# A change to a kernel

A Trainium2 kernel in raw Bass. Each change is traced through the code before it is run; then its result is given, and at the end why.

## The inputs

From the reference program:

~~~python
D_MODEL = 1024
BATCH = 1
SEQ = 512
DEPTH = 1
MEM_LEN = 256
ATT_W = D_MODEL // 2
ATT_HD = 64
ATT_HEADS = ATT_W // ATT_HD
DILATED = ((128, 1), (512, 4), (2048, 16))
BLK = 128
ML_W = D_MODEL // 2
ML_HEADS = 4
ML_HD = ML_W // ML_HEADS
CHUNK = 128
CONV_K = 4
MIX_W = ATT_W + ML_W
SPLITS = [ATT_W, 2 * ATT_W, 3 * ATT_W, 3 * ATT_W + 2 * ML_W, 3 * ATT_W + 3 * ML_W, 3 * ATT_W + 4 * ML_W]
W_IN = 3 * ATT_W + 4 * ML_W + 2 * ML_HEADS
XA_HEADS = 4
XA_HD = D_MODEL // XA_HEADS
D_FF = ((8 * D_MODEL // 3 + 255) // 256) * 256
REL_BUCKETS = 32
REL_MAX_DIST = 2048
ALPHA = (2 * DEPTH) ** 0.25
BETA = (8 * DEPTH) ** -0.25
LN_EPS = 1e-5
NEG = -1e30
kernel_name = 'hymba_dilated_mlstm_macaron_deepnorm'
_drawn_inputs = setup_inputs
def setup_inputs(seed: int = 0) -> dict:
    key = jax.random.key(seed)
    ks = jax.random.split(key, 20)
    f32 = jnp.float32
    nrm = lambda k, shape, scale: jax.random.normal(k, shape, f32) * scale
    return {
        'x': nrm(ks[0], (BATCH, SEQ, D_MODEL), 1.0),
        'mem': nrm(ks[1], (BATCH, MEM_LEN, D_MODEL), 1.0),
        'rel_bias': nrm(ks[2], (REL_BUCKETS, ATT_HEADS), 0.1),
        'ln_g': 1.0 + nrm(ks[3], (DEPTH, 4, D_MODEL), 0.02),
        'ln_b': nrm(ks[4], (DEPTH, 4, D_MODEL), 0.02),
        'ffn_w_gate': nrm(ks[5], (DEPTH, 2, D_MODEL, D_FF), D_MODEL ** -0.5),
        'ffn_w_up': nrm(ks[6], (DEPTH, 2, D_MODEL, D_FF), D_MODEL ** -0.5),
        'ffn_w_down': nrm(ks[7], (DEPTH, 2, D_FF, D_MODEL), BETA * D_FF ** -0.5),
        'w_in': nrm(ks[8], (DEPTH, D_MODEL, W_IN), D_MODEL ** -0.5),
        'conv_w': nrm(ks[9], (DEPTH, CONV_K, 2 * ML_W), CONV_K ** -0.5),
        'conv_b': nrm(ks[10], (DEPTH, 2 * ML_W), 0.02),
        'ig_bias': nrm(ks[11], (DEPTH, ML_HEADS), 0.1),
        'fg_bias': jnp.linspace(3.0, 6.0, ML_HEADS, dtype=f32)[None] + nrm(ks[12], (DEPTH, ML_HEADS), 0.1),
        'ml_norm_g': 1.0 + nrm(ks[13], (DEPTH, ML_W), 0.02),
        'w_out': nrm(ks[14], (DEPTH, MIX_W, D_MODEL), BETA * MIX_W ** -0.5),
        'xq_w': nrm(ks[15], (DEPTH, D_MODEL, D_MODEL), D_MODEL ** -0.5),
        'xkv_w': nrm(ks[16], (DEPTH, D_MODEL, 2 * D_MODEL), D_MODEL ** -0.5),
        'xo_w': nrm(ks[17], (DEPTH, D_MODEL, D_MODEL), BETA * D_MODEL ** -0.5),
    }
def setup_inputs(seed=0):
    import zlib
    import numpy as np
    out = dict(_drawn_inputs(seed))
    spreads = {}
    factors = {'rel_bias': 8.0, 'conv_b': 8.0, 'ig_bias': 8.0, 'ml_norm_g': 8.0}
    for name, (base, spread) in spreads.items():
        noise = np.random.default_rng([zlib.crc32(name.encode()), seed]).standard_normal(out[name].shape)
        drawn = base * np.exp(spread * noise) if base else spread * noise
        out[name] = __import__('jax').numpy.asarray(drawn.astype(out[name].dtype))
    for name, factor in factors.items():
        out[name] = (out[name] * factor).astype(out[name].dtype)
    return out
~~~

## The kernel

This version passes the check below. Parts that the changes do not touch are left out, as marked.

~~~python
import math
from contextlib import ExitStack
import concourse.bass as bass
from concourse import mybir
F32 = mybir.dt.float32
F32R = mybir.dt.float32r
ALU = mybir.AluOpType
ACT = mybir.ActivationFunctionType
AXX = mybir.AxisListType.X
P = 128
LN_EPS = 1e-5
MAX_F32 = 3.4e38
ALPHA = 2 ** 0.25
RAW = 3
SPL = 6
# ... lines 16 to 20 left out
def lin(const, per, i):
    return const if i is None else const + i * per
class Steps:
    def __init__(self, eng, sem):
        self.eng, self.sem, self.base, self.k = eng, sem, 0, 0
# ... lines 26 to 37 left out
def macaron_layer(nc, x, mem_cols, ln_g, ln_b, units, gate_cols, ig_bias, fg_bias, ml_g,
                  bias_by_key, lnm, conv_cols, g_rows, out):
    S, D = x.shape[1], x.shape[2]
    KT = D // P
    NB = S // P
    MB = mem_cols.shape[2] // P
    FT = FFN_TILES
    AH = bias_by_key.shape[0]
    AW = D // 2
    HD = AW // AH
    PAIRS = AH // 2
# ... lines 49 to 56 left out
    assert (S, D, MB, MW // MH, KT, HD, CK) == (512, 1024, 2, P, 8, 64, 4)
    assert FT % 3 == 1 and (FT - TAIL) % SPL == 0 and SPL == 2 * RAW
    U_F1 = KT - 4
    U_VA = U_F1 + 3 * FT
    U_QK = U_VA + 4
    U_C0 = U_QK + 2 * PAIRS
    U_VM = U_C0 + 2
    U_C1 = U_VM + 4
    U_OM = U_C1 + 2
    U_C2 = U_OM + 4
    U_XK = U_C2 + 4
    U_WO = U_XK + KT
    U_XV = U_WO + KT
    U_XQ = U_XV + KT
    U_XO = U_XQ + KT
    U_F2 = U_XO + KT
# ... lines 73 to 79 stand in the diff
    U_CONV = [U_C0, U_C0 + 1, U_C1, U_C1 + 1, U_C2, U_C2 + 1, U_C2 + 2, U_C2 + 3]
    G_QK = NB
    G_C0 = G_QK + 2 * PAIRS
    G_VM = G_C0 + 2
    G_C1 = G_VM + NB
    G_OM = G_C1 + 2
    G_C2 = G_OM + NB
    G_CONV = [G_C0, G_C0 + 1, G_C1, G_C1 + 1, G_C2, G_C2 + 1, G_C2 + 2, G_C2 + 3]
    def evacuated(g):
        return g + 1 if g < G_QK else g + 1 - 2 * PAIRS
    ctx = ExitStack()
    with ctx:
        KB = 1024
        start = -(-nc.sbuf_base // 64) * 64
# ... lines 94 to 107 left out
        whi = [sb(f"whi{s}", [P, D], F32R) for s in range(SPL)]
        wlo = [sb(f"wlo{s}", [P, D], F32R) for s in range(SPL)]
        raw = [sb(f"raw{s}", [P, D]) for s in range(RAW)]
# ... lines 111 to 140 left out
        vs = [at(f"vs{j}", [P, AH, 2 * HD], (hs_at if j < 2 else ar_at) + 4 * j * KB, F32R) for j in range(NB)]
# ... lines 142 to 163 left out
        qs = [[at(f"qs{s}_{e}", [P, S], heads_at[s][e], F32R) for e in range(2)] for s in range(2)]
# ... lines 165 to 181 left out
        kml = at("kml", [P, KT, MB * P], ar + 48 * KB, F32R)
        xph = [at(f"xph{s}", [P, MB, S], ar + (56 + 4 * s) * KB, F32R) for s in range(2)]
        xpl = [at(f"xpl{s}", [P, MB, S], ar + (67 + 21 * s) * KB, F32R) for s in range(2)]
        xp = [at(f"xp{s}", [P, MB * P], ar + (64 + s) * KB) for s in range(3)]
        vmh = at("vmh", [P, MB, D], ar + 72 * KB, F32R)
        vml = at("vml", [P, MB, D], hs_at + 16 * KB, F32R)
        qxh = [at(f"qxh{s}", [P, S], ar + (80 + 2 * s) * KB, F32R) for s in range(4)]
        qxl = [at(f"qxl{s}", [P, S], ar + (40 + 2 * s) * KB, F32R) for s in range(4)]
        squares = [at(f"squares{n}", [P, D], ar + (64 if n < 2 else 32) * KB) for n in range(4)]
        centered = [at(f"centered{n}", [P, D], ar + (68 if n < 2 else 36) * KB) for n in range(4)]
        cursor[0] += 185 * KB // 2
        assert cursor[0] <= start + size, (cursor[0], start + size)
        ps = [ctx.enter_context(nc.psum_tensor(f"ps{b}", [P, 512], F32)) for b in range(8)]
        def sem(name):
# ... lines 196 to 203 stand in the diff
        gb_in = sem("gb_in")
        wb_ready = sem("wb_ready")
# ... lines 206 to 211 stand in the diff
        hhi_done = sem("hhi_done")
        hlo_done = sem("hlo_done")
        wg_hi_done = sem("wg_hi_done")
        wg_done = sem("wg_done")
        eg_ready = sem("eg_ready")
        h_done = sem("h_done")
        grp_done = sem("grp_done")
        acc_done = sem("acc_done")
        mean_done = sem("mean_done")
        rstd_done = sem("rstd_done")
        ln_done = sem("ln_done")
        out_ready = sem("out_ready")
        xtr_done = sem("xtr_done")
        xhi_done = sem("xhi_done")
# ... lines 226 to 228 left out
        head_hi_done = sem("head_hi_done")
        head_lo_done = sem("head_lo_done")
# ... lines 231 to 262 left out
        st_done = sem("st_done")
# ... lines 264 to 285 left out
        a_step = sem("a_step")
        v_step = sem("v_step")
        def transposed(n):
            i = n % NB
            p = ps[2 + n % 2][:, 0:(i + 1) * P]
            return p if i < 2 else p.rearrange("p (j c) -> p j c", c=P)
        def prob_blocks(pa, pb, i):
            if i < 2:
                return pa[:, i * P:(2 * i + 1) * P]
            return pb[:, 0:i + 1, (i - 2) * P:(i - 1) * P]
        block = ctx.enter_context(nc.Block())
        @block.sync
        def _(sp):
            def load(c, i=None):
                if i is not None or c >= RAW:
# ... lines 301 to 309 stand in the diff
                    load(c, i)
            for b in range(NB):
                for h in range(2):
                    c = slice(h * 512, h * 512 + 512)
                    sp.wait_ge(out_ready, 2 * b + h + 1)
                    sp.dma_start(out[0, b * P:(b + 1) * P, c], xn[:, b, c]).then_inc(row_out, 16)
            sp.wait_ge(row_out, 16 * 2 * NB)
        @block.gpsimd
        def _(pool):
            nc.gpsimd.memset(ident[:, :], 0.0).then_inc(pool_step, 1)
            pool.wait_ge(pool_step, 1)
            nc.gpsimd.affine_select(out=ident[:, :], in_=ident[:, :], compare_op=ALU.not_equal, fill=1.0,
                                    base=0, pattern=[[-1, P]], channel_multiplier=1).then_inc(pool_ok, 1)
            nc.gpsimd.memset(wg[:, :, :].bitcast(F32), 0.0).then_inc(pool_ok, 1)
            pool.wait_ge(lo_done, KT - 2)
# ... lines 325 to 339 left out
            for s in range(2):
                for e in range(2):
                    other = slice(HD - e * HD, P - e * HD)
# ... lines 343 to 379 left out
        def _(pe):
            mm = nc.tensor.matmul
            def need(u, i=None):
                pe.wait_ge(lo_done, lin(u + 1, SPL, i))
# ... lines 384 to 387 left out
            def cols_part(u, dst, xh, xl, k0, k1, rows=slice(None), used=True):
                s = u % SPL
                for k in range(k0, k1):
                    last = three(dst, whi[s][:, k * P:(k + 1) * P], wlo[s][:, k * P:(k + 1) * P],
# ... lines 392 to 395 left out
                pe.wait_ge(ln_done, NB * (n - 1) + b + 1)
                for k in range(KT):
                    last = nc.tensor.transpose(ps[2 * b + k // 4][:, (k % 4) * P:(k % 4 + 1) * P],
                                               xn[:, b, k * P:(k + 1) * P], ident[:, :])
                last.then_inc(xtr_done, 1)
            def ffn_up(n):
                u0, xh, xl = U_FFN[n], xth[3 * n], xtl[3 * n]
                def tile(f, i=None):
                    bank = 2 * (f % 3)
                    if i is not None or n or f >= 3:
                        pe.wait_ge(h_done, lin(FT * n + f - 2, 3, i))
                    need(u0 + 2 * f, i)
                    cols_part(u0 + 2 * f, ps[bank][:, :], xh, xl, 0, KT)
                    need(u0 + 2 * f + 1, i)
# ... lines 410 to 419 stand in the diff
                        mm(ps[u][:, :], whi[0][:, cols[u]], xl[:, 0, :], start=False, stop=False)
                    need(0)
                    for u in range(4):
                        last = mm(ps[u][:, :], wlo[0][:, cols[u]], xh[:, 0, :], start=False, stop=False)
                    last.then_inc(unit_used, 1)
                    for k in range(1, KT):
                        need(k)
                        for u in range(4):
                            cols = slice(u * P, (u + 1) * P)
                            last = three(ps[u][:, :], whi[k % SPL][:, cols], wlo[k % SPL][:, cols],
                                         xh[:, k, :], xl[:, k, :], False, k == KT - 1)
                        last.then_inc(unit_used, 1)
                else:
                    pe.wait_ge(xlo_done, NB * 2 + 2)
# ... lines 434 to 449 left out
            def product(n, k, b, start, stop, halves=(0, 1)):
                u0, nk, h0 = DOWN[n]
                u, s = u0 + k, (h0 + k) % SPL
                for half in halves:
                    c = slice(half * 512, half * 512 + 512)
                    last = three(ps[2 * b + half][:, :], hhi[s][:, b * P:(b + 1) * P],
                                 hlo[s][:, b * P:(b + 1) * P], whi[u % SPL][:, c], wlo[u % SPL][:, c],
                                 start, stop)
                return last
            def need_both(n, k, i=None):
                need(DOWN[n][0] + k, i)
                pe.wait_ge(hlo_done, lin(DOWN[n][2] + k + 1, SPL, i))
# ... lines 462 to 468 left out
            def down(n, order, first):
# ... lines 470 to 488 left out
                for b in range(NB):
                    for half in range(2):
                        end = b == NB - 1 and half == 1
                        for k in range(nk - TAIL, nk):
                            if b == 0 and half == 0:
                                need_both(n, k)
                            last = product(n, k, b, False, k == nk - 1, (half,))
                            if end:
                                last.then_inc(unit_used, 1)
                        if not end:
# ... lines 499 to 501 left out
            def rows_block(u0, b, dst, xh, xl):
                for t in range(4):
# ... lines 504 to 506 left out
                    for kk in range(2):
                        k = 2 * t + kk
                        last = three(dst, xh[:, k, b * P:(b + 1) * P], xl[:, k, b * P:(b + 1) * P],
                                     whi[s][:, kk * 512:(kk + 1) * 512], wlo[s][:, kk * 512:(kk + 1) * 512],
# ... lines 511 to 533 left out
            def bank_free(g):
                p, t = divmod(g - 2 - G_QK, 2)
                if g < G_QK + 2:
                    pe.wait_ge(v_lo_done, NB)
                elif p < PAIRS:
                    pe.wait_ge(head_hi_done, 6 * p + (2, 6)[t])
                    pe.wait_ge(head_lo_done, 4 * p + (2, 4)[t])
# ... lines 541 to 547 left out
            project(U_QK, G_QK)
            project(U_QK + 1, G_QK + 1)
# ... lines 550 to 556 left out
            def logits(n):
                h, i = divmod(n, NB)
                p, e = divmod(h, 2)
                if i == 0:
                    pe.wait_ge(head_hi_done, 6 * p + 4 + 2 * e)
                    pe.wait_ge(head_lo_done, 4 * p + 3 + e)
# ... lines 563 to 569 left out
                q = qs[p % 2][e][:, i * P:w]
# ... lines 571 to 615 left out
            project(U_QK + 2, G_QK + 2, 0, 2 * LEAD)
            for n in range(NA):
# ... lines 618 to 621 left out
                if n + LEAD < NA:
                    project(U_QK + 2 + t, G_QK + 2 + t, 2 * k, 2 * k + 2)
                else:
                    rows_group(U_VM, G_VM, n + LEAD - NA)
            for b in range(LEAD, NB):
                attention(NA + b - LEAD)
                rows_group(U_VM, G_VM, b)
            attention(NA + 2)
            def kq(h, j):
                s = NB * h + j
                if j == 0:
                    pe.wait_ge(conv_out, 2 * h + 2)
                if s < 2:
                    pe.wait_ge(lg_done, NA)
                else:
                    pe.wait_ge(st_done, s - 1)
# ... lines 638 to 644 stand in the diff
                    pe.wait_ge(att_out, AH)
                else:
# ... lines 647 to 652 stand in the diff
                                  vx[:, j, h, :], start=j == 0, stop=j == i)
                last.then_inc(mpv_done, 1)
            def mem_key(t):
                if t == 0:
                    pe.wait_ge(pj_ev, evacuated(G_C2 + 3))
                elif t >= 2:
                    pe.wait_ge(xk_ev, t - 1)
                need(U_XK + t)
                for half in range(2):
                    if t == 0:
                        pe.wait_ge(mlo_done, half + 1)
                    cols_part(U_XK + t, ps[6 + t % 2][:, 0:MB * P], mth, mtl, 4 * half, 4 * half + 4)
            for h in range(MH):
                kq(h, 0)
# ... lines 667 to 669 left out
                elif h == 1:
                    project(U_C2, G_C2)
                elif h == 3:
# ... lines 673 to 678 left out
                elif h == 1:
                    project(U_C2 + 1, G_C2 + 1)
                elif h == 3:
# ... lines 682 to 686 left out
                elif h == 1:
                    project(U_C2 + 2, G_C2 + 2)
                    project(U_C2 + 3, G_C2 + 3)
                elif h == 2:
# ... lines 691 to 696 left out
            def first(b):
                if b == 3:
                    pe.wait_ge(xk_ev, KT)
                elif b == 0:
                    pe.wait_ge(st_done, NB * MH)
                elif b == 2:
# ... lines 703 to 708 left out
            for k in range(KT):
# ... lines 710 to 713 left out
                for b in range(MB):
                    for half in range(2):
                        c = slice(half * 512, half * 512 + 512)
                        last = three(ps[2 * b + half][:, :], mth[:, k, b * P:(b + 1) * P],
                                     mtl[:, k, b * P:(b + 1) * P], whi[u % SPL][:, c], wlo[u % SPL][:, c],
# ... lines 719 to 729 left out
            for n in range(NX + 4):
# ... lines 731 to 741 left out
                elif n == NX - NB:
# ... lines 743 to 776 left out
                elif n < NX:
# ... lines 778 to 782 left out
                elif n == NX:
                    pe.wait_ge(xe_done, NX)
                    open_block(2, 0, 0, 2)
                elif n == NX + 1:
# ... lines 787 to 791 left out
        def _(act):
            step = Steps(act, a_step)
            def fn(*a, **k):
                return nc.scalar.activation(*a, **k)
            def split(c, i=None):
                if c >= U_END:
                    return
                act.wait_ge(raw_in[c % RAW], lin(16 * (c // RAW + 1), 16 * SPL // RAW, i))
                if i is not None or c >= SPL:
                    act.wait_ge(unit_used, lin(c - SPL + 1, SPL, i))
                fn(whi[c % SPL][:, :], raw[c % RAW][:, :], ACT.Copy).then_inc(hi_done, 1)
            def split_act(n, k, src, i=None):
                u0, nk, h0 = DOWN[n]
                if i is not None or k >= SPL:
                    act.wait_ge(unit_used, lin(u0 + k - SPL + 1, SPL, i))
                fn(hhi[(h0 + k) % SPL][:, :], src, ACT.Copy).then_inc(hhi_done, 1)
            def x_hi(n, b):
                act.wait_ge(xtr_done, NB * (n - 1) + b + 1)
                for h in range(2):
                    fn(xth[n][:, 4 * h:4 * h + 4, b * P:(b + 1) * P],
                       ps[2 * b + h][:, :].rearrange("p (k c) -> p k c", k=4), ACT.Copy).then_inc(xhi_done, 1)
            def inv_std(n, b):
                act.wait_ge(mean_done, NB * n + b + 1)
                step.link(fn(squares[n][:, :], xn[:, b, :], ACT.Square, bias=nmean[:, b:b + 1],
                             accum_out=sqsum[:, b:b + 1]))
                step.link(fn(rstd[:, b:b + 1], sqsum[:, b:b + 1], ACT.Ln, scale=1.0 / D, bias=eps_col[:, 0:1]))
                fn(rstd[:, b:b + 1], rstd[:, b:b + 1], ACT.Exp, scale=-0.5).then_inc(rstd_done, 1)
# ... lines 819 to 822 left out
            def split_h(n, k, i=None):
                act.wait_ge(h_done, lin(FT * n + k + 1, SPL, i))
                split_act(3 * n, k, h_tile(n, k, i), i)
            def split_mt(n, k):
                if n == 1 and k < PAIRS:
                    act.wait_ge(att_out, 2 * k + 2)
                else:
                    act.wait_ge(mt_ev, k + 1 - PAIRS if n == 1 else MH + k + 1)
                split_act(n, k, mt[n][:, k * S:(k + 1) * S])
            def ffn_up(n):
                u0 = U_FFN[n]
                act.preload_act_table_set("exp_and_others")
                def tile(f, i=None):
                    split(u0 + 2 * f + AHEAD, i)
                    act.wait_ge(unit_used, lin(u0 + 2 * f + 1, SPL, i) if n or f >= 2 or i is not None else KT)
                    if i is not None or n or f >= 3:
                        act.wait_ge(h_done, lin(FT * n + f - 2, 3, i))
                    fn(eg[n][f % 3][:, :], ps[2 * (f % 3)][:, :], ACT.Tanh, scale=0.5).then_inc(eg_ready, 1)
# ... lines 841 to 843 left out
                if n == 0:
                    act.wait_ge(small_in, 16 * SMALL)
                    act.wait_ge(pool_ok, 2)
                    fn(wg[:, :, 0:GW], wg_raw[:, :, :], ACT.Copy).then_inc(wg_hi_done, 1)
# ... lines 848 to 870 left out
            def tail(n):
                ut = DOWN[n][0] + DOWN[n][1] - TAIL
                split(ut + AHEAD)
                inv_std(n, 0)
                split(ut + AHEAD + 1)
                inv_std(n, 1)
                if n < 3:
                    x_hi(n + 1, 0)
                inv_std(n, 2)
                if n < 3:
                    x_hi(n + 1, 1)
                split(ut + AHEAD + 2)
                split(ut + AHEAD + 3)
                inv_std(n, 3)
# ... lines 885 to 901 stand in the diff
            ffn_down(0)
            def evacuate(g, dst, ready, value, func=ACT.Copy, scale=1.0, bank=None):
                act.wait_ge(ready, value)
                src = ps[6 + g % 2 if bank is None else bank][:, :]
                if len(dst.shape) == 3:
                    src = src.rearrange("p (h c) -> p h c", h=dst.shape[1])
                fn(dst, src, func, scale=scale).then_inc(pj_ev, 1)
            def va_block(b):
                ready = (grp_done, b + 1) if b < 3 else (unit_used, U_VA + 4)
                evacuate(b, vs[b][:, :, 0:HD], *ready, bank=2 * b)
            split(U_VA + 4)
            va_block(0)
            split(U_VA + 5)
            va_block(1)
# ... lines 916 to 921 left out
            fn(r_f[:, :], ps[1][32:GW, :], ACT.Copy).then_inc(f_ready, 1)
            fn(r_e[:, :], ps[1][96:64 + GW, :], ACT.Copy).then_inc(f_ready, 1)
            fn(r_a[:, :], ps[1][64:64 + MH, :], ACT.Copy).then_inc(f_ready, 1)
            def half(e):
                return slice(e * HD, e * HD + HD)
            def q_hi(p):
                act.wait_ge(unit_used, U_QK + 2 * p + 1)
                for e in range(2):
                    fn(qs[p % 2][e][half(e), :], ps[6 + G_QK % 2][half(e), :], ACT.Copy, scale=HD ** -0.5)\
                        .then_inc(head_hi_done, 1)
            def k_hi(p, e):
                act.wait_ge(unit_used, U_QK + 2 * p + 2)
                for d in (e, 1 - e):
                    fn(kh[p % 2][e][half(d), :], ps[7 - G_QK % 2][half(e), :], ACT.Copy).then_inc(head_hi_done, 1)
# ... lines 936 to 939 left out
            def conv_tanh(t):
                act.wait_ge(conv_y, t + 1)
                fn(craw[t % 2][:, CK - 1:], cy[t % 2][:, :], ACT.Tanh, scale=0.5).then_inc(conv_tanh_done, 1)
# ... lines 943 to 945 left out
            step.link(fn(r_e[:, :], r_e[:, :], ACT.Exp, scale=-1.0))
            fn(r_e[:, :], r_e[:, :], ACT.Ln, bias=1.0).then_inc(flog_done, 1)
            k_hi(0, 0)
            k_hi(0, 1)
            act.preload_act_table_set("exp_and_others")
            def exp_min():
                act.wait_ge(gcol_ready, 1)
                act.wait_ge(acol_done, 1)
                fn(emin[:, :, :], ps[5][:, 16:32].rearrange("p (b c) -> p b c", b=NB), ACT.Exp)\
                    .then_inc(emin_done, 1)
            def probs(n):
                w = (n % NB + 1) * P
                act.wait_ge(lg_done, n + 1)
                fn(lg[n % 3][:, 0:w], lg[n % 3][:, 0:w], ACT.Exp, bias=nmax[:, n:n + 1], scale=-1.0,
                   accum_out=rsum[:, n:n + 1]).then_inc(p_done, 1)
            def p_hi(n):
# ... lines 962 to 965 left out
                fn(prob_blocks(pah, pbh, i), transposed(n), ACT.Copy).then_inc(p_hi_done, 1)
            def part_copy(h):
                t, e = divmod(h, 2)
                act.wait_ge(pv_done, 2 * h + 2)
                fn(mt[1][half(e), t * S:(t + 1) * S], ps[4 + h % 2][half(1 - e), :], ACT.Copy).then_inc(part_done, 1)
            def mt_copy(h):
                act.wait_ge(ot_done, h + 1)
                t = PAIRS + h
                fn(mt[1][:, t * S:(t + 1) * S], ps[3][:, :], ACT.Copy).then_inc(mt_ev, 1)
            for n in range(NA):
                if n >= 2:
                    p_hi(n - 2)
                if n % NB == 3 and n >= 7:
                    part_copy((n - 7) // NB)
# ... lines 980 to 987 stand in the diff
                    conv_tile(1)
                if n in ATT_SPLITS:
                    split(U_QK + 5 + ATT_SPLITS.index(n))
                probs(n)
                if n == 2:
                    exp_min()
            conv_tanh(0)
            def vm_block(b):
                ready = (grp_done, 3 + b + 1) if b < 3 else (unit_used, U_VM + 4)
                evacuate(G_VM + b, vx[:, b, :, 0:P], *ready)
            def om_block(b):
                ready = (grp_done, 6 + b + 1) if b < 3 else (unit_used, U_OM + 4)
                evacuate(G_OM + b, om[:, b, :], *ready, func=ACT.Tanh, scale=0.5)
            act.wait_ge(pool_ok, 3)
# ... lines 1002 to 1012 left out
            def weights(h, j):
# ... lines 1014 to 1018 left out
                if s >= 2:
                    act.wait_ge(st_done, s - 1)
                last = fn(ew[j % 2][:, 0:P], gdiag[:, s, :], ACT.Exp, scale=-1.0, bias=acol[:, j, h:h + 1])
                if j < NB - 1:
                    last = fn(ew[j % 2][:, P:S - j * P], gsp[:, h, (j + 1) * P:S], ACT.Exp, scale=-1.0,
                              bias=acol[:, j, h:h + 1])
                last.then_inc(e_done, 1)
            def head_std(h0, h1):
                act.wait_ge(hvar_done, h1)
                step.link(fn(hrs[:, h0:h1, :], hmv[:, h0:h1, :, 1], ACT.Ln, bias=eps_col[:, 0:1]))
                fn(hrs[:, h0:h1, :], hrs[:, h0:h1, :], ACT.Exp, scale=-0.5).then_inc(hr_done, 1)
            def mem_hi(b):
                act.wait_ge(mem_in, 16)
                fn(mth[:, 4 * b:4 * b + 4, :], memn[:, 4 * b:4 * b + 4, :], ACT.Copy).then_inc(mhi_done, 1)
            def key_tile(t):
                act.wait_ge(unit_used, U_XK + t + 1)
                fn(km[:, t, :], ps[6 + t % 2][:, 0:MB * P], ACT.Copy).then_inc(xk_ev, 1)
# ... lines 1036 to 1101 left out
            def key_hi(half):
                act.wait_ge(xk_ev, KT)
                act.wait_ge(ln_done, NB * 2)
                rows = slice(4 * half, 4 * half + 4)
                fn(kmh[:, rows, :], km[:, rows, :], ACT.Copy).then_inc(xk_hi_done, 1)
            for k in range(KT):
# ... lines 1108 to 1110 left out
                elif k >= 6:
                    key_hi(k - 6)
            act.wait_ge(unit_used, U_XV + KT)
            for b in range(MB):
                for h in range(2):
                    fn(vmh[:, b, h * 512:(h + 1) * 512], ps[2 * b + h][:, :], ACT.Copy).then_inc(xv_ev, 1)
            def query(t):
                act.wait_ge(unit_used, U_XQ + t + 1)
                fn(qxh[t % 4][:, :], ps[6 + t % 2][:, :], ACT.Copy, scale=XSCALE).then_inc(xq_ev, 1)
# ... lines 1120 to 1123 left out
            for n in range(NX + 5):
                if n % 2 == 0 and 2 <= n <= 12:
                    query(1 + n // 2)
                if 2 <= n < NX + 2:
# ... lines 1128 to 1131 left out
                    fn(xph[h % 2][:, :, i * P:(i + 1) * P],
                       ps[2 + n % 2][:, 0:MB * P].rearrange("p (b c) -> p b c", b=MB), ACT.Copy).then_inc(xt_ev, 1)
                if n < NX:
# ... lines 1135 to 1137 left out
                    fn(xp[n % 3][:, :], ps[n % 2][:, 0:MB * P], ACT.Exp, bias=nmax[:, n:n + 1],
# ... lines 1139 to 1141 left out
                if n >= 7 and (n - 7) % NB < 2:
                    h, c = divmod(n - 7, NB)
                    t = 2 * h + c
                    act.wait_ge(xo_ready, t + 1)
                    fn(mt[2][:, t * S:(t + 1) * S], ps[4 + c][:, :], ACT.Copy).then_inc(mt_ev, 1)
                if n in SPLIT_STEPS:
                    split_mt(2, SPLIT_STEPS.index(n))
            mt_down(2)
            x_hi(3, 3)
            ffn_up(1)
            ffn_down(1)
        @block.vector
        def _(dve):
            v = nc.vector
            step = Steps(dve, v_step)
# ... lines 1157 to 1163 stand in the diff
                u0, nk, h0 = DOWN[n]
                s = (h0 + k) % SPL
                dve.wait_ge(hhi_done, lin(h0 + k + 1, SPL, i))
                v.tensor_tensor(hlo[s][:, :], src, hhi[s][:, :].bitcast(F32), ALU.subtract).then_inc(hlo_done, 1)
            def x_lo(n, b):
                for h in range(2):
                    dve.wait_ge(xhi_done, KT + 2 * (NB * (n - 1) + b) + h + 1)
                    blk = (slice(None), slice(4 * h, 4 * h + 4), slice(b * P, (b + 1) * P))
                    last = v.tensor_tensor(xtl[n][blk], ps[2 * b + h][:, :].rearrange("p (k c) -> p k c", k=4),
                                           xth[n][blk].bitcast(F32), ALU.subtract)
                last.then_inc(xlo_done, 1)
            def norm(n, b):
                for h in range(2):
                    if b < NB - 1 or h == 0:
# ... lines 1178 to 1182 left out
                    half = xn[:, b, h * 512:(h + 1) * 512]
                    step.inc(v.scalar_tensor_tensor(out=half, in0=half, scalar=ALPHA, in1=ps[2 * b + h][:, :],
                                                    op0=ALU.mult, op1=ALU.add, accum_out=xsum[:, b, h:h + 1]))
                dve.wait_ge(v_step, step.base + step.k)
                v.tensor_scalar(nmean[:, b:b + 1], xsum[:, b, 0:1], xsum[:, b, 1:2], -1.0 / D, ALU.add, ALU.mult)\
# ... lines 1188 to 1190 left out
                step.link(v.scalar_tensor_tensor(out=centered[n][:, :], in0=xn[:, b, :], scalar=nmean[:, b:b + 1],
                                                 in1=gb[:, 0, :], op0=ALU.add, op1=ALU.mult))
                dve.wait_ge(rstd_done, NB * n + b + 1)
                if n < 3:
                    v.scalar_tensor_tensor(out=xn[:, b, :], in0=centered[n][:, :], scalar=rstd[:, b:b + 1],
                                           in1=gb[:, 1, :], op0=ALU.mult, op1=ALU.add).then_inc(ln_done, 1)
                else:
                    for h in range(2):
                        c = slice(h * 512, h * 512 + 512)
                        v.scalar_tensor_tensor(out=xn[:, b, c], in0=centered[n][:, c], scalar=rstd[:, b:b + 1],
                                               in1=gb[:, 1, c], op0=ALU.mult, op1=ALU.add).then_inc(out_ready, 1)
# ... lines 1202 to 1206 left out
            def ffn_up(n):
                u0 = U_FFN[n]
                def tile(f, i=None):
# ... lines 1210 to 1212 left out
                    dve.wait_ge(eg_ready, lin(FT * n + f + 1, 3, i))
                    step.link(v.scalar_tensor_tensor(out=e[:, :], in0=e[:, :], scalar=1.0, in1=ps[bank][:, :],
                                                     op0=ALU.add, op1=ALU.mult))
                    dve.wait_ge(unit_used, lin(u0 + 2 * f + 2, SPL, i) if n or f or i is not None else KT)
                    dst = hb[n][:, f * S:(f + 1) * S] if i is None else hb[n][:, bass.ds(f * S + i * (3 * S), S)]
                    v.scalar_tensor_tensor(out=dst, in0=e[:, :], scalar=0.25, in1=ps[bank + 1][:, :],
                                           op0=ALU.mult, op1=ALU.mult).then_inc(h_done, 1)
                for f in range(3):
                    tile(f)
                if n == 0:
                    dve.wait_ge(wg_hi_done, 1)
                    v.tensor_tensor(wg[:, :, 64:], wg_raw[:, :, :], wg[:, :, 0:GW].bitcast(F32), ALU.subtract)\
# ... lines 1225 to 1249 left out
            def tail(n):
                ut = DOWN[n][0] + DOWN[n][1] - TAIL
                split(ut + AHEAD)
                norm(n, 0)
                split(ut + AHEAD + 1)
                norm(n, 1)
                if n < 3:
                    x_lo(n + 1, 0)
                norm(n, 2)
                if n < 3:
                    x_lo(n + 1, 1)
                split(ut + AHEAD + 2)
                split(ut + AHEAD + 3)
                norm(n, 3)
                if n < 3:
# ... lines 1265 to 1279 stand in the diff
            ffn_down(0)
            def v_lo(b):
                dve.wait_ge(pj_ev, b + 1)
                src = ps[2 * b][:, :].rearrange("p (h c) -> p h c", h=AH)
                v.tensor_tensor(vs[b][:, :, HD:], src, vs[b][:, :, 0:HD].bitcast(F32), ALU.subtract)\
                    .then_inc(v_lo_done, 1)
            split(U_VA + 4)
            v_lo(0)
            split(U_VA + 5)
            v_lo(1)
            x_lo(1, 3)
            v_lo(2)
            split(U_VA + 6)
            split(U_VA + 7)
# ... lines 1294 to 1305 stand in the diff
                                kh[p % 2][e][half(e), :].bitcast(F32), ALU.subtract).then_inc(head_lo_done, 1)
            for s in range(2):
                step.link(v.memset(craw[s][:, 0:CK - 1], 0.0))
            step.link(v.memset(r_one[:, :], 1.0))
            split(U_QK + 4)
            dve.wait_ge(f_ready, 2)
            step.link(v.scalar_tensor_tensor(out=r_f[:, :], in0=r_f[:, :], scalar=gbias[:, 1:2], in1=r_e[:, :],
                                             op0=ALU.add, op1=ALU.add))
            v.scalar_tensor_tensor(out=r_e[:, :], in0=r_f[:, :], scalar=-1.0, in1=r_f[:, :],
                                   op0=ALU.mult, op1=ALU.max).then_inc(fabs_done, 1)
# ... lines 1316 to 1322 stand in the diff
            step.link(v.tensor_tensor_scan(r_sum[:, :], r_one[:, :], r_f[:, :], 0.0, ALU.mult, ALU.add))
            dve.wait_ge(ig_done, 1)
            step.link(v.tensor_tensor(r_a[:, :], r_ig[:, :], r_sum[:, :], ALU.subtract))
            step.link(v.tensor_tensor_scan(grow[:, :], r_a[:, :], r_a[:, :], 0.0, ALU.max, ALU.max))
            v.scalar_tensor_tensor(out=r_f[:, :], in0=r_sum[:, :], scalar=-1.0, in1=grow[:, :],
                                   op0=ALU.mult, op1=ALU.subtract).then_inc(rows_done, 1)
            k_lo(0, 0)
            k_lo(0, 1)
            def logits(n):
                h, i = divmod(n, NB)
                w = (i + 1) * P
                dve.wait_ge(lg_ready, n + 1)
                if i == 0:
                    dve.wait_ge(wb_ready, h + 1)
                if n >= 3:
# ... lines 1338 to 1341 left out
            def scale_p(n):
# ... lines 1343 to 1345 left out
                v.tensor_scalar(lg[n % 3][:, 0:w], lg[n % 3][:, 0:w], rinv[:, n:n + 1], None, ALU.mult)\
                    .then_inc(p_scaled, 1)
            def p_lo(n):
                dve.wait_ge(p_hi_done, n + 1)
                v.tensor_tensor(prob_blocks(pal, pbl, n % NB), transposed(n),
                                prob_blocks(pah, pbh, n % NB).bitcast(F32), ALU.subtract).then_inc(p_lo_done, 1)
            def add_part(h):
                t, e = divmod(h, 2)
                dve.wait_ge(part_done, h + 1)
                o = mt[1][half(e), t * S:(t + 1) * S]
                v.tensor_tensor(o, ps[4 + h % 2][half(e), :], o, ALU.add).then_inc(att_out, 1)
            def conv(t):
# ... lines 1358 to 1360 left out
                step.link(v.tensor_scalar(y[:, :], r[:, 0:S], ccol[:, c:c + 1],
                                          ccol[:, CK * KT + c:CK * KT + c + 1], ALU.mult, ALU.add))
                for j in range(1, CK):
                    last = v.scalar_tensor_tensor(out=y[:, :], in0=r[:, j:j + S], scalar=ccol[:, KT * j + c:KT * j + c + 1],
                                                  in1=y[:, :], op0=ALU.mult, op1=ALU.add)
# ... lines 1366 to 1368 left out
            def silu(t):
# ... lines 1370 to 1373 left out
                v.scalar_tensor_tensor(out=qk[t % 4][:, :], in0=e, scalar=1.0, in1=y[:, :],
                                       op0=ALU.add, op1=ALU.mult).then_inc(conv_out, 1)
            for n in range(NA):
                logits(n)
                if n >= 1:
                    scale_p(n - 1)
                if n >= 2:
                    p_lo(n - 2)
                if n == 2:
                    dve.wait_ge(gcol_ready, 1)
                    v.tensor_copy(acol[:, :, :], ps[5][:, 0:16].rearrange("p (b c) -> p b c", b=NB))\
                        .then_inc(acol_done, 1)
                if n % NB == 3 and n >= 7:
                    add_part((n - 7) // NB)
# ... lines 1388 to 1397 stand in the diff
            silu(0)
            p_lo(NA - 2)
            conv(1)
            split(U_VM + 4)
            split(U_VM + 5)
            p_lo(NA - 1)
            silu(1)
            split(U_VM + 6)
            split(U_VM + 7)
            def sigmoid_om(b):
                dve.wait_ge(pj_ev, evacuated(G_OM + b))
                v.tensor_scalar(om[:, b, :], om[:, b, :], 1.0, 0.5, ALU.add, ALU.mult).then_inc(om_done, 1)
            def weigh(h, j):
                s = NB * h + j
# ... lines 1412 to 1418 left out
                v.scalar_tensor_tensor(out=pt[(NA + s) % PTS][:, 0:w], in0=ps[j % 2][:, 0:w], scalar=float(P) ** -0.5 / 4,
                                       in1=ew[j % 2][:, 0:w], op0=ALU.mult, op1=ALU.mult).then_inc(st_done, 1)
            def gated(h):
# ... lines 1422 to 1428 left out
                for c in range(2):
                    step.inc(v.scalar_tensor_tensor(out=den[:, 2 * c:2 * c + 2], in0=num[c], scalar=-1.0,
                                                    in1=emin[:, 2 * c:2 * c + 2, h], op0=ALU.mult, op1=ALU.max))
# ... lines 1432 to 1437 left out
                for i in range(NB):
                    last = v.scalar_tensor_tensor(out=o[:, i, :], in0=ps[4 + i // 2][:, 256 * (i % 2):256 * (i % 2) + P],
                                                  scalar=den[:, i:i + 1], in1=om[:, i, h * P:(h + 1) * P],
                                                  op0=ALU.mult, op1=ALU.mult)
# ... lines 1442 to 1454 left out
            def head_norm(h):
# ... lines 1456 to 1458 left out
                for i in range(NB):
                    step.inc(v.tensor_scalar(o[:, i, :], o[:, i, :], hmv[:, h, i, 0:1], hrs[:, h, i:i + 1],
                                             ALU.subtract, ALU.mult))
                dve.wait_ge(v_step, step.k + step.base)
                gain = mlg[:, h * P:(h + 1) * P].unsqueeze(1).to_broadcast([P, NB, P])
                v.tensor_tensor(o[:, :, :], o[:, :, :], gain, ALU.mult).then_inc(hn_done, 1)
            def mem_lo(b):
                dve.wait_ge(mhi_done, b + 1)
                rows = slice(4 * b, 4 * b + 4)
                v.tensor_tensor(mtl[:, rows, :], memn[:, rows, :], mth[:, rows, :].bitcast(F32), ALU.subtract)\
# ... lines 1469 to 1533 left out
            def key_lo(half):
                dve.wait_ge(xk_hi_done, half + 1)
                rows = slice(4 * half, 4 * half + 4)
                v.tensor_tensor(kml[:, rows, :], km[:, rows, :], kmh[:, rows, :].bitcast(F32), ALU.subtract)\
                    .then_inc(xk_lo_done, 1)
            def query_lo(t):
                dve.wait_ge(xq_ev, t + 1)
                v.scalar_tensor_tensor(out=qxl[t % 4][:, :], in0=ps[6 + t % 2][:, :], scalar=XSCALE,
                                       in1=qxh[t % 4][:, :].bitcast(F32), op0=ALU.mult, op1=ALU.subtract)\
                    .then_inc(xq_lo_done, 1)
            for k in range(KT):
# ... lines 1545 to 1547 left out
                elif k >= 6:
                    key_lo(k - 6)
            for b in range(MB):
                for h in range(2):
                    dve.wait_ge(xv_ev, 2 * b + h + 1)
                    c = slice(h * 512, (h + 1) * 512)
                    v.tensor_tensor(vml[:, b, c], ps[2 * b + h][:, :], vmh[:, b, c].bitcast(F32), ALU.subtract)\
# ... lines 1555 to 1559 left out
            def xp_lo(m):
# ... lines 1561 to 1563 left out
                v.tensor_tensor(xpl[h % 2][blk], ps[2 + m % 2][:, 0:MB * P].rearrange("p (b c) -> p b c", b=MB),
                                xph[h % 2][blk].bitcast(F32), ALU.subtract).then_inc(xt_lo_done, 1)
# ... lines 1566 to 1569 left out
            def divide_x(n):
                dve.wait_ge(xe_done, n + 1)
                step.link(v.reciprocal(rinv[:, n:n + 1], rsum[:, n:n + 1]))
                v.tensor_scalar(xp[n % 3][:, :], xp[n % 3][:, :], rinv[:, n:n + 1], None, ALU.mult)\
                    .then_inc(xp_done, 1)
            for n in range(NX + 2):
# ... lines 1576 to 1587 left out
                if n in SPLIT_STEPS:
                    split_mt(2, SPLIT_STEPS.index(n))
# ... lines 1590 to 1605 left out
def kernel(**inputs):
# ... lines 1607 to 1629 left out
    units = [np.concatenate([x_cols[:, k], gate[:, k, 0:P], up[:, k, 0:P], gate[:, k, P:], up[:, k, P:]], axis=1)
             for k in range(dim // P)]
    units += ffn(0, 2) + rows4(2 * att)
    for t in range(att // P):
        units += [cols(w_in, t), cols(w_in, att // P + t)]
    def conv_pair(h):
        return [cols(w_in, 3 * att // P + h), cols(w_in, 4 * att // P + h)]
    units += conv_pair(0) + rows4(5 * att) + conv_pair(1) + rows4(6 * att) + conv_pair(2) + conv_pair(3)
    units += [cols(xkv, t) for t in range(dim // P)] + rows(a['w_out'][0]) + rows(xkv[:, dim:])
    units += [cols(a['xq_w'][0], t) for t in range(dim // P)] + rows(a['xo_w'][0]) + ffn(1, 0)
# ... lines 1640 to 1645 left out
    named = [('x', x), ('mem_cols', by_k(a['mem'][0].T)), ('ln_g', a['ln_g']), ('ln_b', a['ln_b']),
             ('units', np.stack(units)), ('gate_cols', gate_cols), ('ig_bias', a['ig_bias']),
# ... lines 1648 to 1659 left out
~~~

## The check

Each version is built for the chip and then run in the instruction-level simulator with its race detector on. The run must end, and the outputs must be finite and agree with the reference within bounds. A version can fail by a data race, a semaphore race, a deadlock, NaN or inf, wrong values, a read of memory that it has not written, or a refusal by the build. The simulator fills memory that was never written with NaN and refuses most reads of bytes that still belong to an earlier tile.

## Change 1, to the kernel above

~~~diff
--- before.py
+++ after.py
@@ -73,7 +73,7 @@
     U_END = U_F2 + 3 * FT
     U_FFN = [U_F1, U_F2]
     assert units.shape[0] == U_END and U_END % SPL == 0
-    SPLIT_STEPS = [9, 10, 12, 13]
+    SPLIT_STEPS = [9, 10, 11, 12]
     LEAD = 2
     ATT_SPLITS = [1, 5, 9, 13, 17, 21, 25, 27, 29]
     DOWN = [(U_F1 + 2 * FT, FT, 0), (U_WO, KT, FT), (U_XO, KT, FT + KT), (U_F2 + 2 * FT, FT, FT + 2 * KT)]
@@ -196,8 +196,6 @@
             return ctx.enter_context(nc.semaphore(name))
         x_in = [sem(f"x_in{b}") for b in range(NB)]
         raw_in = [sem(f"raw_in{s}") for s in range(RAW)]
-        first_x_in = sem("first_x_in")
-        first_hi_done = sem("first_hi_done")
         wb_in = [sem(f"wb_in{s}") for s in range(2)]
         small_in = sem("small_in")
         mem_in = sem("mem_in")
@@ -206,6 +204,7 @@
         row_out = sem("row_out")
         pool_ok = sem("pool_ok")
         pool_step = sem("pool_step")
+        first_hi_done = sem("first_hi_done")
         hi_done = sem("hi_done")
         lo_done = sem("lo_done")
         unit_used = sem("unit_used")
@@ -301,9 +300,7 @@
                     sp.wait_ge(lo_done, lin(c - RAW + 1, SPL, i))
                 src = units[c] if i is None else units[bass.ds(c + i * SPL, 1)].rearrange("a p c -> (a p) c")
                 sp.dma_start(raw[c % RAW][:, :], src).then_inc(raw_in[c % RAW], 16)
-            sp.dma_start(raw[0][:, 0:S], units[0][:, 0:S]).then_inc(first_x_in, 16)
-            sp.dma_start(raw[0][:, S:], units[0][:, S:]).then_inc(raw_in[0], 16)
-            for c in range(1, SPL):
+            for c in range(SPL):
                 load(c)
             with sp.Fori(1, U_END // SPL) as i:
                 for c in range(SPL):
@@ -410,10 +407,9 @@
                     cols_part(u0 + 2 * f + 1, ps[bank + 1][:, :], xh, xl, 0, KT)
                 if n == 0:
                     cols = [slice(u * P, (u + 1) * P) for u in range(4)]
-                    pe.wait_ge(hi_done, 1)
+                    pe.wait_ge(first_hi_done, 1)
+                    pe.wait_ge(xhi_done, 1)
                     for u in range(4):
-                        if u == 2:
-                            pe.wait_ge(first_hi_done, 1)
                         mm(ps[u][:, :], whi[0][:, cols[u]], xh[:, 0, :], start=True, stop=False)
                     pe.wait_ge(first_lo_done, 1)
                     for u in range(4):
@@ -638,7 +634,6 @@
                 mm(ps[j % 2][:, 0:S - j * P], qk[(2 * h + 1) % 4][:, j * P:(j + 1) * P],
                    qk[(2 * h) % 4][:, j * P:S], start=True, stop=True).then_inc(kq_done, 1)
             def numerators(h):
-                pe.wait_ge(st_done, NB * (h + 1))
                 if h == 0:
                     pe.wait_ge(pj_ev, evacuated(G_VM + NB - 1))
                     pe.wait_ge(pool_ok, 3)
@@ -647,6 +642,7 @@
                     pe.wait_ge(fin1_done, h)
                 for i in range(NB):
                     c = 256 * (i % 2)
+                    pe.wait_ge(st_done, NB * h + i + 1)
                     for j in range(i + 1):
                         slot = (NA + NB * h + j) % PTS
                         last = mm(ps[4 + i // 2][:, c:c + P + 1], pt[slot][:, (i - j) * P:(i - j + 1) * P],
@@ -885,17 +881,13 @@
                 if n < 3:
                     x_hi(n + 1, 2)
             def split_opening(k):
-                if k == 0:
-                    act.wait_ge(first_x_in, 16)
-                else:
-                    act.wait_ge(raw_in[k % RAW], 16 * (k // RAW + 1))
+                act.wait_ge(raw_in[k % RAW], 16 * (k // RAW + 1))
                 fn(xth[0][:, k, :], raw[k % RAW][:, 0:S], ACT.Copy).then_inc(xhi_done, 1)
                 if k == 0:
-                    act.wait_ge(raw_in[0], 16)
+                    return
                 if k >= SPL:
                     act.wait_ge(unit_used, k - SPL + 1)
-                end = 256 if k == 0 else 512
-                fn(whi[k % SPL][:, 0:end], raw[k % RAW][:, S:S + end], ACT.Copy).then_inc(hi_done, 1)
+                fn(whi[k % SPL][:, 0:512], raw[k % RAW][:, S:], ACT.Copy).then_inc(hi_done, 1)
             for k in range(KT):
                 split_opening(k)
             ffn_up(0)
@@ -980,8 +972,8 @@
                 p, m = divmod(n + LEAD, 8)
                 if m == 4 and p < PAIRS - 1:
                     q_hi(p + 1)
-                elif m < 2 and 0 < p < PAIRS:
-                    k_hi(p, m)
+                elif m in (0, 2) and 0 < p < PAIRS:
+                    k_hi(p, m // 2)
                 elif n == NA - 4 - LEAD:
                     conv_tile(0)
                 elif n == NA - LEAD:
@@ -1157,7 +1149,7 @@
             def split(c, i=None):
                 if c >= U_END:
                     return
-                dve.wait_ge(hi_done, lin(c + 1, SPL, i))
+                dve.wait_ge(hi_done, lin(c, SPL, i))
                 v.tensor_tensor(wlo[c % SPL][:, :], raw[c % RAW][:, :], whi[c % SPL][:, :].bitcast(F32),
                                 ALU.subtract).then_inc(lo_done, 1)
             def split_act(n, k, src, i=None):
@@ -1265,15 +1257,16 @@
                     x_lo(n + 1, 2)
             step.link(v.memset(eps_col[:, :], LN_EPS))
             dve.wait_ge(raw_in[0], 16)
-            v.tensor_copy(whi[0][:, 256:512], raw[0][:, S + 256:]).then_inc(first_hi_done, 1)
+            v.tensor_copy(whi[0][:, 0:512], raw[0][:, S:]).then_inc(first_hi_done, 1)
             for k in range(KT):
                 dve.wait_ge(xhi_done, k + 1)
                 last = v.tensor_tensor(xtl[0][:, k, :], raw[k % RAW][:, 0:S], xth[0][:, k, :].bitcast(F32), ALU.subtract)
                 if k == 0:
                     last.then_inc(first_lo_done, 1)
-                dve.wait_ge(hi_done, k + 1)
                 if k == 0:
                     dve.wait_ge(first_hi_done, 1)
+                else:
+                    dve.wait_ge(hi_done, k)
                 v.tensor_tensor(wlo[k % SPL][:, 0:512], raw[k % RAW][:, S:], whi[k % SPL][:, 0:512].bitcast(F32),
                                 ALU.subtract).then_inc(lo_done, 1)
             ffn_up(0)
@@ -1294,12 +1287,11 @@
             v_lo(3)
             def half(e):
                 return slice(e * HD, e * HD + HD)
-            def q_lo(p):
-                for e in range(2):
-                    dve.wait_ge(head_hi_done, 6 * p + 1 + e)
-                    v.scalar_tensor_tensor(out=qs[p % 2][e][half(1 - e), :], in0=ps[6 + G_QK % 2][half(e), :],
-                                           scalar=HD ** -0.5, in1=qs[p % 2][e][half(e), :].bitcast(F32),
-                                           op0=ALU.mult, op1=ALU.subtract).then_inc(head_lo_done, 1)
+            def q_lo(p, e):
+                dve.wait_ge(head_hi_done, 6 * p + 1 + e)
+                v.scalar_tensor_tensor(out=qs[p % 2][e][half(1 - e), :], in0=ps[6 + G_QK % 2][half(e), :],
+                                       scalar=HD ** -0.5, in1=qs[p % 2][e][half(e), :].bitcast(F32),
+                                       op0=ALU.mult, op1=ALU.subtract).then_inc(head_lo_done, 1)
             def k_lo(p, e):
                 dve.wait_ge(head_hi_done, 6 * p + 4 + 2 * e)
                 v.tensor_tensor(kl[p % 2][e][half(e), :], ps[7 - G_QK % 2][half(e), :],
@@ -1316,7 +1308,8 @@
             dve.wait_ge(f_ready, 3)
             v.scalar_tensor_tensor(out=r_ig[:, :], in0=ps[1][0:MH, :], scalar=gbias[:, 0:1], in1=r_a[:, :],
                                    op0=ALU.add, op1=ALU.add).then_inc(ig_done, 1)
-            q_lo(0)
+            q_lo(0, 0)
+            q_lo(0, 1)
             dve.wait_ge(flog_done, 1)
             step.link(v.scalar_tensor_tensor(out=r_f[:, :], in0=r_f[:, :], scalar=0.0, in1=r_e[:, :],
                                              op0=ALU.min, op1=ALU.subtract))
@@ -1388,10 +1381,10 @@
                 if n in ATT_SPLITS:
                     split(U_QK + 5 + ATT_SPLITS.index(n))
                 p, m = divmod(n + LEAD, 8)
-                if m == 4 and p < PAIRS - 1:
-                    q_lo(p + 1)
-                elif m < 2 and 0 < p < PAIRS:
-                    k_lo(p, m)
+                if m in (4, 6) and p < PAIRS - 1:
+                    q_lo(p + 1, m // 2 - 2)
+                elif m in (0, 2) and 0 < p < PAIRS:
+                    k_lo(p, m // 2)
                 if n == 29:
                     conv(0)
             scale_p(NA - 1)
~~~

### Trace

1. The diff, in order.
 - `SPLIT_STEPS` goes from [9, 10, 12, 13] to [9, 10, 11, 12]. It touches hhi/hlo slots, `mt_ev`, `hhi_done`.
 - `first_x_in` goes; `first_hi_done` is declared later.
 - SP: unit 0 loads in one DMA through `load(0)`, signalling `raw_in[0]`.
 - PE opening: waits become `first_hi_done` 1 and `xhi_done` 1.
 - `numerators`: one `st_done` wait becomes one per `i` (pt slots, ps[4..5]).
 - ACT `split_opening`: k=0 makes only `xth`; `hi_done` loses one increment.
 - ACT `k_hi(p, 1)` moves from m=1 to m=2.
 - DVE `split` waits `hi_done` at c.
 - DVE opening: the copy covers all of `whi[0][:, 0:512]`; waits shift.
 - DVE `q_lo` is cut in two (m=4, 6); `k_lo` runs at m=0, 2.

2. Unit 0 load. `load(0)` has no slot wait, since c < RAW. It fills raw[0], 1024 columns, and brings `raw_in[0]` to 16, the same total as before. ACT `split_opening(0)` waits 16 and copies raw[0][:, 0:512] into xth[0][:, 0, :], giving `xhi_done` 1. DVE waits 16 as well, then copies raw[0][:, 512:1024]. Can the second load into raw[0], `load(3)`, overtake a reader or meet the first wait? It waits `lo_done` 1, from DVE's wlo[0] subtraction. That comes after DVE's waits on `xhi_done` 1 and `first_hi_done` 1, so ACT's read and DVE's copy have finished. DVE's xtl read precedes the subtraction on a queue the Trainium skill calls strict FIFO. The load is ordered behind every reader.

3. Who writes whi[0] before PE reads it? DVE: `v.tensor_copy(whi[0][:, 0:512], raw[0][:, S:])`, SBUF to SBUF, the same dtypes as the old 256-column copy. PE waits `first_hi_done` 1 for it and `xhi_done` 1 for xth, then uses columns 0 to 511 for u=0..3. It then waits `first_lo_done` for xtl, and `need(0)`, `lo_done` 1, for wlo[0]. The DVE read of whi[0] follows DVE's own wait on `first_hi_done`, so that same-engine dependency has its semaphore. Every operand of the opening has a named producer.

4. Reuse of whi[0]: ACT at k=6 waits `unit_used` 1, which PE gives after `need(0)`. The chain DVE copy, DVE subtraction, PE, ACT is whole, so neither the write-after-write nor the write-after-read is open.

5. Counts of `hi_done`. ACT returns at k=0 and increments for k=1..7, so `hi_done` equals k after unit k. DVE's opening waits `hi_done, k` for k=1..7: at k=1, value 1 means whi[1]; at k=7, value 7 means unit 7, in whi[1]. In `split(c)`, c=8 waits 8: seven openings plus unit 8. In a runtime loop `lin(c, SPL, i)` grows by 6 with six splits a trip, and the last unit, U_END-1, is met by U_END-1 increments. The old `c + 1` would have hung; `c` matches. `xhi_done` still reaches KT=8, since its increment stands before the return, so `KT + 2 * ...` in `x_lo` holds. No printed wait on `hi_done` keeps the old base; the omitted lines cannot be checked.

6. PE for k≥1: `need(k)` is `lo_done` k+1. That follows DVE's waits on `xhi_done` k+1 and `hi_done` k, and DVE's xtl write ahead of it. All four operands are covered.

7. `numerators`. For i it reads pt slots for j=0..i, and `pe.wait_ge(st_done, NB * h + i + 1)` covers exactly s=NB*h..NB*h+i. At h=0, i=0: value 1, slot s=0. At h=1, i=2: value 7, s=4..6. At h=3, i=3: value 16. Could `st_done` run out of order? It comes from `weigh` on DVE alone, and `kq` for s waits `st_done` s-1, which keeps the scores in sequence.

8. Did the removed wait also protect ps[4..5]? Those banks were read by `add_part` (`att_out` AH, still awaited at h=0) and by `gated` (`fin1_done` h, still awaited). `weigh` reads ps[0..1], so the earlier start of numerators meets no reader in its own banks. The increment of `fin1_done` is in omitted lines, but its wait is unchanged. The i=3 trip ends at the old threshold NB*(h+1), so later PE work starts no earlier relative to `st_done`. Each trip asks for less than before, so no new cycle arises there.

9. ACT and DVE attention steps. PAIRS=4, NA=32, LEAD=2, n+2=8p+m. For p=1: `k_hi(1,0)` at n=6, `k_hi(1,1)` at n=8 (before, 7). `q_hi(2)` is at n=10, `q_lo(2,0)` at n=10, `q_lo(2,1)` at n=12, `k_lo(2,0)` at n=14. For pair 1, q comes at n=2 and 4. Orders stay q0, q1, k0, k1 in both counters, so the values `6 * p + 1 + e` and `6 * p + 4 + 2 * e` mean the same work.

10. Are consumers in time? `logits(8)` needs `head_hi_done` 10 and `head_lo_done` 7: ACT reaches 10 and DVE 7 at n=6. `logits(12)` needs 12 and 8, reached at n=8. For the last pair, `logits(24)` needs 22 and 15 (n=22) and `logits(28)` needs 24 and 16 (n=24).

11. Banks 6 and 7. The preloop project call and the pairs of k suggest t,k=divmod(n+2,4). The next q project begins at n=14 for pair 3 and waits hi 14 and lo 10: `q_lo(2,1)` at DVE n=12. The next k project, pair 2, begins at n=10 and waits hi 12, lo 8: n=8. G_C0 begins at n=22, needing lo 14 from n=20; G_C0+1 at n=26, needing lo 16 from n=24. The waits in `bank_free` are explicit, so the bytes are safe whatever the pace. A wait cycle would need DVE or ACT at those steps to depend on PE two steps later; what is printed at step n asks for `logits(n)`, `p_hi(n-2)` and completed projects. The omitted PE loop header leaves only a small doubt.

12. PSUM collision between ACT `k_hi(p,1)` and DVE `k_lo(p,0)` on ps[7]? They read `half(1)` and `half(0)`, partitions 64–127 and 0–63. The Trainium skill's PSUM page says different quadrants of one bank run clean. q on ps[6] divides the same way. The later `q_lo` at m=6 only reads a bank held by `head_lo_done`.

13. Does the new condition swallow a branch? n=26 gives p=3, m=4: neither attention branch, so `conv_tile(0)` runs. n=30 gives p=4, m=0: excluded by `p < PAIRS`, so `conv_tile(1)` runs. n=0 gives p=0, excluded. ATT_SPLITS are all odd and the new steps are even, so the differing positions of `split` on ACT and DVE do not interlock.

14. `SPLIT_STEPS`. ACT copies mt[2] tiles t=0..3 at n=7, 8, 11, 12, ahead of `split_mt` in the same trip. `split_mt(2,2)` at 11 waits `mt_ev` 4+3=7, given by that trip's copy; k=3 at 12 waits 8. These are ACT's own earlier instructions. The slots are (FT+KT+k)%6 with FT=22: 0 to 3, as before.

15. DVE at n=11 now waits on `hhi_done` from ACT n=11, which waits `xo_ready` 3. That is head 1 (scores 4 to 7), whose last `xp_lo(7)` appears to fall at DVE n=9 by the loop length NX+2. At n=12 the need is `xo_ready` 4, the same head. ACT's exponent at n=11 needs DVE's maximum for 11, which stands before `split_mt` if lines 1576 to 1587 hold it. No cycle is shown; those omitted lines are the weakest point.

16. Weighing. No data race, miscount or unwritten read is found. The riskiest new access is PE's read of whi[0] now written by DVE alone, closed by `pe.wait_ge(first_hi_done, 1)`. The `hi_done` shift is consistent on producer and consumer. The residual risk is a deadlock at steps 11 and 12 through omitted lines. The forecast is a pass.

Verdict before the run: it passes the check (chance of passing: 88 in 100).

### Result

The version passed the check. It also gave the right result on a Trainium2 chip.

## Why change 1 passed

A near version failed with a semaphore race:

~~~text
SemaphoreRace: Activation (I-4690) increments semaphore 116:hi_done from 1 to 2 and is not ordered after PE (I-387)'s wait for it >= 1, which can be met by DVE (I-6035) (incremented it to 1) and also by this update: on hardware the wait may pass after either.
~~~

From that version to this one:

~~~diff
--- before.py
+++ after.py
@@ -205,4 +205,5 @@
         pool_ok = sem("pool_ok")
         pool_step = sem("pool_step")
+        first_hi_done = sem("first_hi_done")
         hi_done = sem("hi_done")
         lo_done = sem("lo_done")
@@ -407,5 +408,5 @@
                 if n == 0:
                     cols = [slice(u * P, (u + 1) * P) for u in range(4)]
-                    pe.wait_ge(hi_done, 1)
+                    pe.wait_ge(first_hi_done, 1)
                     pe.wait_ge(xhi_done, 1)
                     for u in range(4):
@@ -1149,5 +1150,5 @@
                 if c >= U_END:
                     return
-                dve.wait_ge(hi_done, lin(c + 1, SPL, i))
+                dve.wait_ge(hi_done, lin(c, SPL, i))
                 v.tensor_tensor(wlo[c % SPL][:, :], raw[c % RAW][:, :], whi[c % SPL][:, :].bitcast(F32),
                                 ALU.subtract).then_inc(lo_done, 1)
@@ -1257,5 +1258,5 @@
             step.link(v.memset(eps_col[:, :], LN_EPS))
             dve.wait_ge(raw_in[0], 16)
-            v.tensor_copy(whi[0][:, 0:512], raw[0][:, S:]).then_inc(hi_done, 1)
+            v.tensor_copy(whi[0][:, 0:512], raw[0][:, S:]).then_inc(first_hi_done, 1)
             for k in range(KT):
                 dve.wait_ge(xhi_done, k + 1)
@@ -1263,5 +1264,8 @@
                 if k == 0:
                     last.then_inc(first_lo_done, 1)
-                dve.wait_ge(hi_done, k + 1)
+                if k == 0:
+                    dve.wait_ge(first_hi_done, 1)
+                else:
+                    dve.wait_ge(hi_done, k)
                 v.tensor_tensor(wlo[k % SPL][:, 0:512], raw[k % RAW][:, S:], whi[k % SPL][:, 0:512].bitcast(F32),
                                 ALU.subtract).then_inc(lo_done, 1)
~~~

The place most likely to break is the opening of unit 0, where DVE, not ACT, now writes all of `whi[0][:, 0:512]`. PE's first matmuls must wait for that write. This version signals it with `.then_inc(first_hi_done, 1)`, and PE waits `pe.wait_ge(first_hi_done, 1)`. DVE is the only engine that increments this semaphore, so value 1 can mean nothing else.

The near version signalled the copy on `hi_done`, which ACT also increments for k=1. Nothing orders ACT's increment after DVE's. ACT waits only for `raw_in[1]`, and its own queue comes before. The message names this pair: PE's I-387 waits for >= 1, which DVE's I-6035 meets, or ACT's I-4690. If ACT came first, PE could read `whi[0]` before the copy landed; that outcome was not run. The rule is that an increment which could meet a `>=` wait in place of one that it counted must be ordered after that wait or after the increments that it counted.

Since DVE signals `first_hi_done` and ACT returns at k=0, `hi_done` is now ACT's alone: k after unit k. DVE therefore waits `hi_done, k` in the opening and `lin(c, SPL, i)` in `split`, which keeps the last unit, U_END-1, reachable with U_END-1 increments.

The trace in hindsight. In step 8, "Each trip asks for less than before" holds for i=0 to 2 only, since the i=3 trip asks for the same NB*(h+1), which still adds no cycle. Steps 3 and 5 decided it: DVE's own semaphore for whi[0], and the `hi_done` count shifted by one at every printed wait. Step 3 did not state that mixing DVE's increment with ACT's on `hi_done` would have been the hazard. Steps 8, 11 and 15 leaned on left-out lines: where `fin1_done` is incremented, the PE loop header, and the `xp_lo` and maximum placement. The clean run shows no deadlock there in the simulator, and the chip run gave the right result, which settles the doubts of steps 11 and 15 for these inputs.

To carry over. When a write moves to another engine, check that its completion semaphore is incremented by that engine alone or that each increment which a wait does not count is ordered after that wait or after the increments that it counted, and recount every wait on the semaphore it left.
